# A change to a kernel

A Trainium2 kernel in raw Bass. Each change is traced through the code before it is run; then its result is given, and at the end why.

## The inputs

From the reference program:

~~~python
D_MODEL = 1024
BATCH = 1
SEQ = 512
DEPTH = 1
CTX_LEN = 256
GRID_W = 64
N_MIXERS = 3
ALPHA = (2 * DEPTH) ** 0.25
BETA = (8 * DEPTH) ** -0.25
LN_EPS = 1e-6
RMS_EPS = 1e-6
N_MOD = 6
FFN_HIDDEN = -(-8 * D_MODEL // (3 * 256)) * 256
POOL_WINDOWS = (2, 4, 8, 16)
N_POOL_GROUPS = len(POOL_WINDOWS)
POOL_GROUP_DIM = D_MODEL // N_POOL_GROUPS
HGRN_HEAD_DIM = 128
HGRN_HEADS = D_MODEL // HGRN_HEAD_DIM
HGRN_CHUNK = 64
NA_HEAD_DIM = 64
NA_HEADS = D_MODEL // NA_HEAD_DIM
NA_ROWS = 8
NA_COLS = 16
NA_QBLOCK = 16
NA_KBAND = 32
N_POOL_LAYERS = len(range(0, DEPTH, N_MIXERS))
N_HGRN_LAYERS = len(range(1, DEPTH, N_MIXERS))
N_NA_LAYERS = len(range(2, DEPTH, N_MIXERS))
DEPTH_2 = 2
N_MIXERS_2 = 2
N_MLA_LAYERS = (DEPTH_2 + 1) // N_MIXERS_2
N_HYENA_LAYERS = DEPTH_2 // N_MIXERS_2
MLA_HEADS = 8
QK_NOPE_DIM = 128
QK_ROPE_DIM = 64
V_HEAD_DIM = 128
Q_LORA_RANK = 384
KV_LORA_RANK = 256
MLA_IN_DIM = Q_LORA_RANK + KV_LORA_RANK + QK_ROPE_DIM
ROPE_THETA = 10000.0
def setup_inputs(seed=0):
    out = dict(first_inputs(seed))
    for name, value in second_inputs(seed + 1).items():
        if name != "x":
            out[name + "_2"] = value
    return out
def setup_inputs(seed=0):
    import zlib
    import numpy as np
    out = dict(_drawn_inputs(seed))
    spreads = {}
    factors = {'pool_scale': 8.0,
     'mla_g_q_2': 8.0,
     'mla_g_kv_2': 8.0,
     'hy_freq_2': 3.381,
     'ln2_g_2': 2.762,
     'hy_d_bias_2': 2.853,
     'ln2_b_2': 5.025}
    for name, (base, spread) in spreads.items():
        noise = np.random.default_rng([zlib.crc32(name.encode()), seed]).standard_normal(out[name].shape)
        drawn = base * np.exp(spread * noise) if base else spread * noise
        out[name] = __import__('jax').numpy.asarray(drawn.astype(out[name].dtype))
    for name, factor in factors.items():
        out[name] = (out[name] * factor).astype(out[name].dtype)
    return out
~~~

## The kernel

This version passes the check below. Parts that the changes do not touch are left out, as marked.

~~~python
import math
from contextlib import ExitStack
import numpy as np
import concourse.bass as bass
from concourse import mybir
F32 = mybir.dt.float32
F32R = mybir.dt.float32r
I32 = mybir.dt.int32
ACT = mybir.ActivationFunctionType
ALU = mybir.AluOpType
AX_X = mybir.AxisListType.X
P = 128
T = 512
D = 1024
KD = D // P
FF = 2816
KF = FF // P
# ... lines 18 to 20 left out
KQ, KKV = RQ // P, RKV // P
# ... lines 22 to 37 left out
for _name, _n in (("c", KD), ("mod_b", 48), ("ln_g0", KD), ("ln_b0", KD), ("ln_g1", KD), ("ln_b1", KD),
# ... lines 39 to 56 left out
class Signals:
    def __init__(self, new):
        self.w_landed = [new("w_landed_even"), new("w_landed_odd")]
        self.w_hi = new("w_hi")
        self.w_lo = new("w_lo")
        self.w_used = new("w_used")
        self.params_in = new("params_in")
        self.x_in = new("x_in")
        self.hy_small_in = new("hy_small_in")
        self.fw_out_in = new("fw_out_in")
        self.dft_in = new("dft_in")
        self.const_in = new("const_in")
        self.ident_in = new("ident_in")
        self.consts_made = new("consts_made")
        self.dve_self = new("dve_self")
        self.act_self = new("act_self")
        self.pool_self = new("pool_self")
        self.silu_c = new("silu_c")
        self.mlp = new("mlp")
        self.sin_arg = new("sin_arg")
        self.hid = new("hid")
        self.dft_hi = new("dft_hi")
        self.dft_lo = new("dft_lo")
# ... lines 80 to 86 stand in the diff
        self.flt_lo_pool = new("flt_lo_pool")
        self.flt_lo_dve = new("flt_lo_dve")
        self.spectrum = new("spectrum")
        self.odd_copied = new("odd_copied")
        self.bfly = new("bfly")
        self.spec_out = new("spec_out")
        self.affine = new("affine")
        self.pool_in = new("pool_in")
        self.x_scaled = new("x_scaled")
        self.narrow = new("narrow")
        self.diff = new("diff")
        self.diff_hi = new("diff_hi")
        self.diff_lo_pool = new("diff_lo_pool")
        self.diff_lo_dve = new("diff_lo_dve")
        self.x_ready = new("x_ready")
        self.x_sum = new("x_sum")
        self.ln_mean = new("ln_mean")
        self.ln_centred = new("ln_centred")
        self.ln_square = new("ln_square")
# ... lines 106 to 192 left out
class Buffers:
    def __init__(self, nc, ctx):
        self.ps = ctx.enter_context(nc.psum_tensor("ps", [P, 8, 512], F32))
        low = -(-nc.sbuf_base // 64) * 64
        sb = Place(nc, low)
# ... lines 198 to 204 left out
        self.MOD = sb("mod_x", [P, 48])
        self.icnt = sb("pool_1_over_count", [P, 4, 2 * PAD])
        self.AFF = sb("affine", [P, 7, 2, KD])
        self.ident = sb("identity", [P, P])
        self.mean_w = sb("mean_weights", [P, P])
        self.lead_w = sb("lead_weights", [P, P])
        self.ones = sb("ones", [P, P])
        self.stat = sb("stat", [P, 4, 4])
        self.x_sum = sb("x_sum", [P, T])
        self.minus_half = sb("minus_half", [P, 4])
        norm_at = sb.at
        sb = Place(nc, norm_at)
        self.sq = sb("n_squares", [P, 4, T])
        self.sq_sum = sb("n_sum_of_squares", [P, T])
        self.val = sb("n_values", [P, KD, T])
        stage_at = sb.at
        sb = Place(nc, stage_at)
        self.HH = sb("f_hidden_hi", [P, KF, T], F32R)
        self.HL = sb("f_hidden_lo", [P, KF, T], F32R)
        self.CA = sb("f_value", [P, 2, T])
        self.CG = sb("f_gate", [P, 2, T])
# ... lines 226 to 234 stand in the diff
        self.fsd = sb("fw_out_sum_diff", [P, 2, 2, D])
        self.hidn = sb("filter_hidden", [P, T])
        self.red = sb("sin_turns", [HY_W, T])
        self.decay = sb("decay", [P, 4, D])
        self.flt = sb("filter_taps", [P, 4, T])
        self.odd = sb("odd_spectrum", [P, 2, T])
        self.kspec = sb("filter_spectra", [P, 2, 4, T])
        assert sb.at <= nc.sbuf_usable_end
        self.fwo = self.X[0:HY_W, :, :].rearrange("p (o d h) t -> p o d (h t)", o=2, d=2)
        self.tabr = self.WR[:, :, :].rearrange("p s (b m) -> p (s b) m", m=P)
        self.tabh, self.tabl = (t[:, 4:8, :].rearrange("p k (b m) -> p (k b) m", m=P) for t in (self.AH, self.AL))
        self.flh, self.fll = self.AH[:, 0:4, :], self.AL[:, 0:4, :]
        sb = Place(nc, stage_at)
        self.hx = sb("pool_in", [P, KD, T + 2 * PAD])
        sb = Place(nc, norm_at)
        self.sums_n = sb("pool_sums_narrow", [P, 4, T + 2 * PAD])
        self.scratch_n = sb("pool_scratch_narrow", [P, 1, T + 2 * PAD])
        self.scratch_w = sb("pool_scratch_wide", [P, 2, T + 2 * PAD])
        self.edge = sb("pool_edges", [P, 4, PAD])
        assert sb.at <= stage_at
        sb = Place(nc, stage_at + 4 * KD * (T + 2 * PAD))
        self.df = sb("pool_diff", [P, KD, T])
        sb = Place(nc, norm_at)
        self.QH = sb("q_hi", [P, 6, T], F32R)
        self.QL = sb("q_lo", [P, 6, T], F32R)
        sb.at = max(sb.at, stage_at)
# ... lines 261 to 282 left out
        sb = Place(nc, heads_at)
# ... lines 284 to 286 left out
        sb = Place(nc, norm_at)
# ... lines 288 to 290 left out
        sb.at = max(sb.at, stage_at)
# ... lines 292 to 296 left out
        sb = Place(nc, y_at)
# ... lines 298 to 304 left out
    def par_all(self, name):
        at, n = PARAMS[name]
        return self.PV[:, at:at + n]
    def mod(self, i):
        return self.MOD[:, 8 * i:8 * i + 8]
    def norms(self):
        AFF, par_all = self.AFF, self.par_all
        return (
            (EPS_1, (AFF[:, 1, 0, :], AFF[:, 1, 1, :]), (AFF[:, 2, 0, :], AFF[:, 2, 1, :])),
            (EPS_1, (par_all("ln_g1"), par_all("ln_b1")), (ALPHA_2, AFF[:, 3, 1, :])),
            (EPS_2, (par_all("a_g0"), par_all("a_b0")), (ALPHA_2, AFF[:, 4, 1, :])),
            (EPS_2, (par_all("f_g0"), par_all("f_b0")), (ALPHA_2, AFF[:, 5, 1, :])),
            (EPS_2, (par_all("a_g1"), par_all("a_b1")), (ALPHA_2, AFF[:, 6, 1, :])),
            (EPS_2, None, (par_all("f_g1"), par_all("f_b1"))),
        )
MC = 3
N_TRANSFERS = 16
# ... lines 322 to 338 left out
    def mark(self, instruction):
        instruction.then_inc(self.sem, 1)
        self.n += 1
        return self.n
def tensor_program(PE, B, S):
    ps, AH, AL = B.ps, B.AH, B.AL
    def mm3(o, lh, ll, rh, rl, start, stop, **kw):
        PE.matmul(o, lh, rh, start=start, stop=False, **kw)
        PE.matmul(o, lh, rl, start=False, stop=False, **kw)
        return PE.matmul(o, ll, rh, start=False, stop=stop, **kw)
# ... lines 349 to 370 left out
    def filters():
# ... lines 372 to 382 left out
            for q in range(4):
                ins = PE.matmul(ps[:, q, :], B.hidn[:, q * P:(q + 1) * P],
                                B.fsd[:, kind, order, n * 512:(n + 1) * 512], start=True, stop=True)
            ins.then_inc(S.taps, 1)
        def transforms(v):
            kind = v % 2
            PE.wait_ge(S.dft_lo, 1)
            PE.wait_ge(S.bfly, 4 * v) if v else None
            for group, (f, parity) in enumerate(DFT_GROUPS):
                bank = 5 if parity else 4 + 2 * f
                if group == 3:
                    PE.wait_ge(S.odd_copied, 2 * v + 1)
                for k in range(2):
                    b = dft_block(kind, parity, k, f)
                    q = 2 * parity + k
                    if q % 2:
                        PE.wait_ge(S.flt_lo_dve, 2 * v + q // 2 + 1)
                    else:
                        PE.wait_ge(S.flt_lo_pool, 2 * v + q // 2 + 1)
# ... lines 402 to 414 stand in the diff
        taps(0)
        for v in range(8):
# ... lines 417 to 424 stand in the diff
        for cc in range(2):
            wh, wl = chunk(cc)
            for g2 in range(2):
                g = 2 * cc + g2
                if g < 2:
                    PE.wait_ge(S.diff_lo_pool, 2 * g + 2)
                else:
                    PE.wait_ge(S.diff_lo_dve, 2 * g - 2)
                for m in range(2):
                    if g == 3:
                        PE.wait_ge(S.x_ready, m + 1)
                    for k in range(2):
                        b = (g2 * 2 + m) * 2 + k
                        ins = mm3(ps[:, POOL_BANKS[2 * g + m], :], wh[:, b, :], wl[:, b, :], AH[:, 2 * g + k, :],
                                  AL[:, 2 * g + k, :], k == 0, k == 1)
            ins.then_inc(S.w_used, 1)
    def columns(slot, data, start):
        for q in range(4):
            ins = PE.matmul(ps[:, 7, 4 * slot + q:4 * slot + q + 1], data[:, q * P:(q + 1) * P], B.mean_w[:, 0:1],
                            start=(start and q == 0), stop=False, skip_group_check=True)
        return ins
    def inverse_rows_of(i, bank):
        PE.wait_ge(S.ln_power, i + 1)
        for q in range(4):
            ins = PE.matmul(ps[:, bank, q * P:(q + 1) * P], B.stat[:, 1, q:q + 1].broadcast_to([P, P]),
# ... lines 450 to 484 left out
    def ffn(f, i):
# ... lines 486 to 489 left out
        for j in range(1, KF):
# ... lines 491 to 495 left out
            elif conv is None:
# ... lines 497 to 507 left out
        after = i + 1
        for m in range(KD):
            if m >= 2:
                PE.wait_ge(S.x_ready, 8 * after + m - 1)
            for k in range(KF):
# ... lines 513 to 517 left out
                if (m, k) == (LEAD, 4):
                    leading_mean(after)
# ... lines 520 to 523 left out
                elif k == KF - 1:
                    ins.then_inc(S.down_done, 1)
    def attention():
        base = FIRST_CHUNK["mla_in"]
        def sum_squares(m):
            bank, first = (6, m == 0) if m < KQ else (7, m == KQ)
            PE.wait_ge(S.lat_sq, m + 1)
            for q in range(4):
                ins = PE.matmul(ps[:, bank, q:q + 1], B.sq2[:, m % 2, q * P:(q + 1) * P], B.ones[:, 0:1],
                                start=(first and q == 0), stop=(m in (KQ - 1, KQ + KKV - 1)), skip_group_check=True)
            ins.then_inc(S.lat_sum, 1)
        def inverse_rows(g):
            PE.wait_ge(S.rms_power, g + 1)
            PE.wait_ge(S.lat, 4 * g + 1)
            for q in range(4):
                ins = PE.matmul(ps[:, 4 * g, q * P:(q + 1) * P], B.stat[:, 2 * g + 1, q:q + 1].broadcast_to([P, P]),
# ... lines 540 to 558 left out
        for g in range(N_GROUPS):
# ... lines 560 to 595 left out
            slot = (c + 5) % 2
            for q in range(4):
# ... lines 598 to 602 left out
                for k in range(KKV):
                    ins = mm3(ps[:, 4 + q, :], AH[:, KQ + k, cols], AL[:, KQ + k, cols],
                              B.WH[:, slot, k * T:(k + 1) * T], B.WL[:, slot, k * T:(k + 1) * T],
# ... lines 606 to 641 left out
    def hyena():
# ... lines 643 to 649 left out
        def turn_z(half):
# ... lines 651 to 659 left out
            for q in range(4):
                for m in range(4):
                    zt_ = B.U[:, 4 * n + m, :].rearrange("p (t two) -> p two t", two=2)
                    src = zt_[:, q // 2, (q % 2) * P:(q % 2 + 1) * P]
                    ins = PE.transpose(ps[:, 4 + q, m * P:(m + 1) * P], src, B.ident[:, :])
                ins.then_inc(S.z_turned, 1)
        def forward(half, f):
            first = 4 if f == 0 else 0
# ... lines 668 to 671 left out
            for kind in range(2):
                for parity in range(2):
                    for k in range(2):
                        b = dft_block(kind, parity, k, f)
                        ins = mm3(ps[:, first + 2 * kind + parity, :], B.FH[:, b, :], B.FL[:, b, :],
# ... lines 677 to 717 left out
    norm(1)
    attention()
    norm(2)
    ffn(1, 2)
    norm(3)
    hyena()
    norm(4)
    ffn(2, 4)
    norm(5)
def product_slot(B, s):
    slot = s % 3
    return (B.YH[:, slot], B.YL[:, slot]) if slot < 2 else (B.AH[:, 0:4, :], B.AL[:, 0:4, :])
def scalar_program(SC, B, S):
    ps, X, AH = B.ps, B.X, B.AH
    def w_hi(c):
        if c >= N_CHUNKS:
            return
        if c >= 2:
            SC.wait_ge(S.w_used, c - 1)
# ... lines 737 to 744 stand in the diff
            SC.activation(B.hidn[0:HY_W, :], B.flt[0:HY_W, 0, :], ACT.Sin).then_inc(S.hid, 1)
            if layer == 0:
                SC.wait_ge(S.dft_in, 16)
                SC.activation(B.tabh[:, :, :], B.tabr, ACT.Copy).then_inc(S.dft_hi, 1)
        for v in range(8):
            for q in range(4):
                SC.wait_ge(S.decayed, 4 * v + q + 1)
                if v:
                    SC.wait_ge(S.spectrum, 4 * v)
                SC.activation(B.flh[:, q, :], B.flt[:, q, :], ACT.Copy).then_inc(S.flt_hi, 1)
            for f, group in ((0, 1), (1, 4)):
                SC.wait_ge(S.spectrum, 4 * v + group)
                if v:
                    SC.wait_ge(S.bfly, 4 * v)
                SC.activation(B.odd[:, f, :], ps[:, 5, :], ACT.Copy).then_inc(S.odd_copied, 1)
            if v % 4 == 3:
                order = v // 4
                SC.wait_ge(S.bfly, 4 * v + 4)
                for f in range(2):
                    SC.dma_start(B.spectra[order, 1, f], B.kspec[:, f, :, :]).then_inc(S.spec_out, 16)
    def pooling():
# ... lines 766 to 768 left out
        for at, k in enumerate(POOL_ORDER):
            SC.wait_ge(S.pool_in, at + 1)
            SC.activation(X[:, k, :], X[:, k, :], ACT.Copy, scale=ALPHA_1).then_inc(S.x_scaled, 1)
# ... lines 772 to 787 left out
    def norm(i):
# ... lines 789 to 806 left out
        for k in range(KD + 1):
            if k < KD:
                SC.wait_ge(S.ln_scaled, 8 * i + k + 1)
                SC.activation(AH[:, k, :], B.val[:, k, :], ACT.Identity,
                              bias=to_a[1][:, k:k + 1]).then_inc(S.ln_hi, 1)
            if k and not own_gain:
                SC.activation(X[:, k - 1, :], B.val[:, k - 1, :], ACT.Identity, scale=keep[0],
                              bias=keep[1][:, k - 1:k]).then_inc(S.ln_keep, 1)
        if own_gain:
            for k in range(KD):
                SC.wait_ge(S.ln_scaled_x, k + 1)
                SC.activation(X[:, k, :], X[:, k, :], ACT.Identity,
                              bias=keep[1][:, k:k + 1]).then_inc(S.ln_keep, 1)
    def ffn(f):
        up, down, conv = FFNS[f]
        layer = f - 1
        base = FIRST_CHUNK[up]
        def first(j):
            c, u = base + 2 * j, j % 2
            SC.wait_ge(S.w_used, c + 1)
# ... lines 827 to 832 stand in the diff
                    SC.wait_ge(S.hidden, KF * f + j - 1)
                SC.activation(B.CA[:, u, :], ps[:, 2 * u, :], ACT.Copy,
                              scale=B.par(conv, 3 * j + 1)).then_inc(S.cv_mid, 1)
        def second(j):
            c, u = base + 2 * j + 1, j % 2
            if conv is None:
                return
            SC.wait_ge(S.w_used, c + 1)
            SC.activation(B.CG[:, u, :], ps[:, 2 * u + 1, :], ACT.Copy,
                          scale=B.par(conv, 3 * KF + 3 * j + 1)).then_inc(S.cv_mid, 1)
            SC.wait_ge(S.cv_done, 44 * layer + 2 * j + 2)
            SC.activation(B.CG[:, u, :], B.CG[:, u, :], ACT.Silu).then_inc(S.gate, 1)
        w_hi(base + 2)
        first(0)
        for j in range(1, KF):
            w_hi(base + 2 * j + 1)
            second(j - 1)
            w_hi(base + 2 * j + 2)
            first(j)
        second(KF - 1)
        base = FIRST_CHUNK[down]
        for k in range(KF):
# ... lines 855 to 858 left out
            elif k + 1 == 19:
                square(2 * f + 1, 5)
            elif k + 1 == 21:
# ... lines 862 to 870 left out
    def attention():
# ... lines 872 to 892 left out
        for g in range(N_GROUPS):
            c = base + 6 * g
            def exponent(h, q):
# ... lines 896 to 899 left out
                SC.activation(B.PB[:, q, :], ps[:, q, :], ACT.Exp, bias=B.sm[:, q, 1:2], scale=SM_SCALE,
                              accum_out=B.sm[:, q, 2:3]).then_inc(S.exped, 1)
# ... lines 902 to 937 left out
    def hyena():
        base = FIRST_CHUNK["hy_in"]
        def mid(m):
            SC.wait_ge(S.w_used, base + m + 1)
            SC.activation(B.U[:, m, :], ps[:, m % 4, :], ACT.Copy,
                          scale=B.par("hy_short", 3 * m + 1)).then_inc(S.branch_mid, 1)
# ... lines 944 to 965 left out
        def prod_hi(half, f):
            s = 2 * half + f
            high, _ = product_slot(B, s)
            for i, (part, dst) in enumerate(PRODUCT_SUMS):
# ... lines 970 to 972 left out
                SC.activation(high[:, part, :], X[:, dst, :], ACT.Copy).then_inc(S.prod_hi, 1)
# ... lines 974 to 1005 left out
def gpsimd_program(GP, B, S):
    own = Chain(S.pool_self)
    def w_lo(c):
        GP.wait_ge(S.w_hi, c + 1)
        GP.tensor_tensor(B.WL[:, c % 2, :], B.WR[:, c % 2, :], f32(B.WH[:, c % 2, :]),
                         ALU.subtract).then_inc(S.w_lo, 1)
    def w_los(name, skip=0):
        n = dict(STREAM)[name]
        for c in range(FIRST_CHUNK[name] + skip, FIRST_CHUNK[name] + n):
            w_lo(c)
    def power(row):
        return GP.tensor_tensor(B.stat[:, row + 1, :], B.stat[:, row, :], B.minus_half[:, :], ALU.pow)
    def filters():
        cleared = own.mark(GP.memset(B.fsd[:, :, :, :], 0.0))
        GP.wait_ge(S.fw_out_in, 16)
        GP.wait_ge(S.pool_self, cleared)
        GP.tensor_tensor(B.fsd[0:HY_W, 0, :, :], B.fwo[:, :, 0], B.fwo[:, :, 1], ALU.add).then_inc(S.fw_sums, 1)
        GP.tensor_tensor(B.fsd[0:HY_W, 1, :, :], B.fwo[:, :, 0], B.fwo[:, :, 1], ALU.subtract).then_inc(S.fw_sums, 1)
        GP.wait_ge(S.dft_hi, 1)
        GP.tensor_tensor(B.tabl[:, :, :], B.tabr, f32(B.tabh[:, :, :]), ALU.subtract).then_inc(S.dft_lo, 1)
        for v in range(8):
            for q in (0, 2):
                GP.wait_ge(S.flt_hi, 4 * v + q + 1)
                GP.tensor_tensor(B.fll[:, q, :], B.flt[:, q, :], f32(B.flh[:, q, :]),
# ... lines 1030 to 1036 stand in the diff
        for k in range(4):
            w = POOL_WINDOWS[k // 2]
            GP.wait_ge(S.pool_in, POOL_ORDER.index(k) + 1)
            bufs = (B.scratch_n[:, 0, :], B.sums_n[:, k, :])
            steps = w.bit_length() - 1
            src, lo, hi, width, at = B.hx[:, k, :], 1, 0, 2, steps % 2
            low_edge, high_edge = 1, L
            while True:
                if done is not None:
                    GP.wait_ge(S.pool_self, done)
                dst = bufs[at % 2]
                ins = GP.tensor_tensor(dst[:, low_edge:high_edge], src[:, low_edge - lo:high_edge - lo],
                                       src[:, low_edge + hi:high_edge + hi], ALU.add)
                if width == w:
                    ins.then_inc(S.narrow, 1)
                    break
                done = own.mark(ins)
                src, lo, hi = dst, width // 2, width // 2
                low_edge, high_edge = low_edge + lo, high_edge - hi
                width, at = 2 * width, at + 1
            GP.wait_ge(S.narrow, k + 1)
        for k in range(4):
            GP.wait_ge(S.diff_hi, 2 * k + 1)
            if k == 0:
                GP.wait_ge(S.spectrum, 32)
            GP.tensor_tensor(B.AL[:, k, :], B.df[:, k, :], f32(B.AH[:, k, :]), ALU.subtract).then_inc(S.diff_lo_pool, 1)
        w_lo(1)
        w_lo(2)
    def norm(i):
        if i == 0:
            w_lo(FIRST_CHUNK[AFTER_NORM[i]] + 1)
        GP.wait_ge(S.ln_stat, i + 1)
# ... lines 1069 to 1078 left out
    def attention():
# ... lines 1080 to 1082 left out
        GP.wait_ge(S.rms_var, 1)
# ... lines 1084 to 1086 left out
        GP.wait_ge(S.rms_var, 2)
# ... lines 1088 to 1091 left out
    def hyena():
        w_los("hy_in", 2)
        w_lo(FIRST_CHUNK["hy_out"])
        def minus_products(half, f):
            s = 2 * half + f
            GP.wait_ge(S.minus_part, 2 * s + 2)
            GP.wait_ge(S.filter_in, 16 * (s + 1))
            if s == 0:
                GP.wait_ge(S.x_spilled, 16 * KD)
            own.mark(GP.tensor_tensor(B.X[:, 6, :], B.X[:, 2, :], B.KS[:, 1, :], ALU.mult))
            t = own.mark(GP.tensor_tensor(B.X[:, 7, :], B.X[:, 3, :], B.KS[:, 3, :], ALU.mult))
            GP.wait_ge(S.pool_self, t)
            GP.tensor_tensor(B.X[:, 6, :], B.X[:, 6, :], B.X[:, 7, :], ALU.subtract).then_inc(S.v_cos, 1)
            own.mark(GP.tensor_tensor(B.X[:, 2, :], B.X[:, 2, :], B.KS[:, 3, :], ALU.mult))
            t = own.mark(GP.tensor_tensor(B.X[:, 3, :], B.X[:, 3, :], B.KS[:, 1, :], ALU.mult))
            GP.wait_ge(S.pool_self, t)
            GP.tensor_tensor(B.X[:, 2, :], B.X[:, 2, :], B.X[:, 3, :], ALU.add).then_inc(S.v_sin, 1)
# ... lines 1109 to 1126 left out
def vector_program(VE, B, S):
    ps, X, AH, AL = B.ps, B.X, B.AH, B.AL
    own = Chain(S.dve_self)
    def after(t):
        VE.wait_ge(S.dve_self, t)
    def reduced(arg, turns):
        after(own.mark(VE.tensor_scalar(turns, arg, INV_2PI, ROUND, ALU.mult, ALU.add)))
        after(own.mark(VE.tensor_scalar(turns, turns, ROUND, None, ALU.subtract)))
        for part in (PI2_A, PI2_B, PI2_C):
            after(own.mark(VE.scalar_tensor_tensor(out=arg, in0=turns, scalar=-part, in1=arg,
                                                   op0=ALU.mult, op1=ALU.add)))
        return VE.tensor_scalar(arg, arg, PI_LOW, -PI_LOW, ALU.min, ALU.max)
    def filters():
        VE.memset(B.ones[:, :], 1.0).then_inc(S.consts_made, 1)
        VE.memset(B.minus_half[:, :], -0.5).then_inc(S.consts_made, 1)
        VE.memset(B.mean_w[:, :], 1.0 / D).then_inc(S.consts_made, 1)
        VE.memset(B.lead_w[:, :], 1.0 / (LEAD * P)).then_inc(S.consts_made, 1)
        VE.memset(B.hidn[:, :], 0.0).then_inc(S.consts_made, 1)
        VE.wait_ge(S.hy_small_in, 48)
        for layer in range(3):
            VE.wait_ge(S.mlp, layer + 1)
            arg = B.flt[0:HY_W, 0, :]
            at = 2 * HY_W
            after(own.mark(VE.tensor_scalar(arg, ps[0:HY_W, 0, :], B.fws[:, at + layer:at + layer + 1],
                                            B.fws[:, at + 3:at + 4], ALU.add, ALU.mult)))
            reduced(arg, B.red[:, :]).then_inc(S.sin_arg, 1)
        def decays(v):
            n = v % 4 // 2
            VE.wait_ge(S.taps, v + 1)
            if v:
                VE.wait_ge(S.flt_lo_pool, 2 * v)
                VE.wait_ge(S.flt_lo_dve, 2 * v)
            else:
                VE.wait_ge(S.hid, 3)
            for q in range(4):
# ... lines 1162 to 1185 stand in the diff
        for v in range(8):
            kind = v % 2
            for q in (1, 3):
                VE.wait_ge(S.flt_hi, 4 * v + q + 1)
                VE.tensor_tensor(B.fll[:, q, :], B.flt[:, q, :], f32(B.flh[:, q, :]),
                                 ALU.subtract).then_inc(S.flt_lo_dve, 1)
            modulate(2 * v)
            if v < 7:
                decays(v + 1)
            for f in range(2):
                VE.wait_ge(S.odd_copied, 2 * v + f + 1)
                VE.wait_ge(S.spectrum, 4 * v + (2, 3)[f])
                if kind == 0 and f == 0 and v:
                    VE.wait_ge(S.spec_out, 32 * (v // 2))
                VE.tensor_tensor(B.kspec[:, f, 2 * kind, :], ps[:, 4 + 2 * f, :], B.odd[:, f, :],
                                 ALU.add).then_inc(S.bfly, 1)
                VE.tensor_tensor(B.kspec[:, f, 2 * kind + 1, :], ps[:, 4 + 2 * f, :], B.odd[:, f, :],
# ... lines 1203 to 1210 stand in the diff
        after(own.mark(VE.tensor_tensor(AFF[:, 1, 1, :], par_all("ln_b0"), AFF[:, 1, 1, :], ALU.mult)))
        own.mark(VE.tensor_tensor(AFF[:, 1, 1, :], AFF[:, 1, 1, :], B.mod(3), ALU.add))
        own.mark(VE.tensor_tensor(AFF[:, 0, 1, :], B.mod(2), par_all("pool_scale"), ALU.mult))
        own.mark(VE.tensor_scalar(AFF[:, 2, 0, :], par_all("ln_g0"), ALPHA_1, None, ALU.mult))
        for row, b, alpha in ((2, "ln_b0", ALPHA_1), (3, "ln_b1", ALPHA_2), (4, "a_b0", ALPHA_2),
                              (5, "f_b0", ALPHA_2)):
            own.mark(VE.tensor_scalar(AFF[:, row, 1, :], par_all(b), alpha, None, ALU.mult))
        after(own.n)
        VE.tensor_scalar(AFF[:, 6, 1, :], par_all("a_b1"), ALPHA_2, None, ALU.mult).then_inc(S.affine, 1)
    def pooling():
        hx, df, edge = B.hx, B.df, B.edge
        own.mark(VE.memset(hx[:, :, 0:PAD], 0.0))
        after(own.mark(VE.memset(hx[:, :, PAD + T:], 0.0)))
        VE.wait_ge(S.x_in, 16 * KD)
        VE.wait_ge(S.affine, 1)
        for k in POOL_ORDER:
            VE.tensor_scalar(hx[:, k, PAD:PAD + T], X[:, k, :], B.AFF[:, 0, 0, k:k + 1], B.MOD[:, k:k + 1],
                             ALU.mult, ALU.add).then_inc(S.pool_in, 1)
        def wide(k):
# ... lines 1230 to 1232 left out
            src, lo, hi, width, at = hx[:, k, :], 1, 0, 2, steps % 2
            low_edge, high_edge = 1, L
            while True:
                dst = B.scratch_w[:, at % 2, :]
                t = own.mark(VE.tensor_tensor(dst[:, low_edge:high_edge], src[:, low_edge - lo:high_edge - lo],
                                              src[:, low_edge + hi:high_edge + hi], ALU.add))
                after(t)
                if width == w:
                    return dst
                src, lo, hi = dst, width // 2, width // 2
                low_edge, high_edge = low_edge + lo, high_edge - hi
                width, at = 2 * width, at + 1
        def difference(k, total):
# ... lines 1246 to 1252 left out
            after(own.n)
            for side, (cols, at) in enumerate(sides):
                ins = VE.tensor_tensor(df[:, k, cols], edge[:, 2 * (k // 4) + side, :], hx[:, k, at], ALU.subtract)
                if side == 0:
                    after(own.mark(ins))
# ... lines 1258 to 1267 left out
        for cc in range(2):
            VE.wait_ge(S.w_used, cc + 1)
            for m in range(4 * cc, 4 * cc + 4):
                VE.wait_ge(S.x_scaled, POOL_ORDER.index(m) + 1)
                VE.scalar_tensor_tensor(out=X[:, m, :], in0=ps[:, POOL_BANKS[m], :], scalar=B.AFF[:, 0, 1, m:m + 1],
                                        in1=X[:, m, :], op0=ALU.mult, op1=ALU.add).then_inc(S.x_ready, 1)
    def norm(i):
# ... lines 1275 to 1279 left out
        if i == 0:
# ... lines 1281 to 1284 left out
            VE.tensor_scalar(var, ps[:, 7, 0:4], eps, None, ALU.add).then_inc(S.ln_stat, 1)
        else:
# ... lines 1287 to 1289 left out
            after(own.mark(VE.tensor_copy(sums, ps[:, 7, 0:8])))
            after(own.mark(VE.tensor_tensor(d2, B.stat[:, 3, :], B.stat[:, 3, :], ALU.mult)))
            VE.scalar_tensor_tensor(out=var, in0=B.stat[:, 2, :], scalar=eps, in1=d2, op0=ALU.add,
# ... lines 1293 to 1297 left out
        def scaled(k, columns, dst):
            return VE.scalar_tensor_tensor(out=dst, in0=X[:, k, :], scalar=columns[:, k:k + 1], in1=ps[:, 3, :],
                                           op0=ALU.mult, op1=ALU.mult)
        def low(k):
            VE.wait_ge(S.ln_hi, 8 * i + k + 1)
            VE.scalar_tensor_tensor(out=AL[:, k, :], in0=B.val[:, k, :], scalar=bias[:, k:k + 1],
                                    in1=f32(AH[:, k, :]), op0=ALU.add, op1=ALU.subtract).then_inc(S.ln_lo, 1)
        early = 0 if i == 0 else 4
        for k in range(KD + 1):
            if k < KD:
                if i:
                    after(marks[k])
# ... lines 1310 to 1314 left out
            elif k > early and to_a is not None:
# ... lines 1316 to 1319 left out
    def gather(i, done, banks, factor=None):
        def add(m):
            VE.wait_ge(*done(m))
            return VE.scalar_tensor_tensor(out=X[:, m, :], in0=ps[:, banks[m], :],
                                           scalar=1.0 if factor is None else factor[:, m:m + 1], in1=X[:, m, :],
                                           op0=ALU.mult, op1=ALU.add).then_inc(S.x_ready, 1)
        def add_square(k):
# ... lines 1327 to 1329 left out
            VE.tensor_tensor(B.sq_sum[:, :], B.sq[:, 0, :] if k == 1 else B.sq_sum[:, :], B.sq[:, k % 4, :],
                             ALU.add).then_inc(S.sq_added, 1)
        VE.wait_ge(S.ln_keep, 8 * i)
        for m in range(LEAD):
            add(m)
            if m:
                VE.wait_ge(S.x_ready, 8 * i + m + 1)
                if m > 1:
                    after(total)
                ins = VE.tensor_tensor(B.x_sum[:, :], X[:, 0, :] if m == 1 else B.x_sum[:, :], X[:, m, :], ALU.add)
# ... lines 1340 to 1350 left out
        after(own.n)
        add(5)
        for k in range(1, 6):
            add_square(k)
        add(6)
        VE.wait_ge(S.x_ready, 8 * i + 7)
        partial = own.mark(VE.tensor_tensor(B.x_sum[:, :], X[:, 5, :], X[:, 6, :], ALU.add))
        add_square(6)
        add(7)
        VE.wait_ge(S.x_ready, 8 * i + 8)
        after(partial)
        VE.tensor_tensor(B.x_sum[:, :], B.x_sum[:, :], X[:, 7, :], ALU.add).then_inc(S.y_sum, 1)
        add_square(7)
    def conv_taps(dst, bank, name, k):
        after(own.mark(VE.scalar_tensor_tensor(out=dst[:, 1:T], in0=ps[:, bank, 0:T - 1], scalar=B.par(name, k),
                                               in1=dst[:, 1:T], op0=ALU.mult, op1=ALU.add)))
        return VE.scalar_tensor_tensor(out=dst[:, 0:T - 1], in0=ps[:, bank, 1:T], scalar=B.par(name, k + 2),
                                       in1=dst[:, 0:T - 1], op0=ALU.mult, op1=ALU.add)
    def ffn(f, i):
# ... lines 1370 to 1372 left out
        def first(j):
# ... lines 1374 to 1377 left out
        def second(j):
# ... lines 1379 to 1390 left out
            after(own.mark(VE.tensor_copy(B.HH[:, j, :], B.HF[:, u, :])))
            VE.tensor_tensor(B.HL[:, j, :], B.HF[:, u, :], f32(B.HH[:, j, :]), ALU.subtract).then_inc(S.hidden_lo, 1)
        if f == 0:
            VE.wait_ge(S.spec_out, 128)
        first(0)
        for j in range(1, KF):
            second(j - 1)
            first(j)
# ... lines 1399 to 1402 left out
    def attention():
# ... lines 1404 to 1406 left out
        after(own.mark(VE.tensor_copy(angle, B.posi)))
        after(own.mark(VE.tensor_scalar(angle, angle, B.rc[:, 0:1], None, ALU.mult)))
        reduced(angle, B.turns).then_inc(S.rope_angle, 1)
        VE.wait_ge(S.rope_angle, 1)
        after(own.mark(VE.scalar_tensor_tensor(out=B.turns, in0=angle, scalar=-1.0, in1=angle,
                                               op0=ALU.mult, op1=ALU.max)))
        VE.tensor_scalar(B.turns, B.turns, -1.0, math.pi / 2, ALU.mult, ALU.add).then_inc(S.rope_turns, 1)
        def rms(g, rank, summed):
            VE.wait_ge(S.lat_sum, summed)
            VE.tensor_scalar(B.stat[:, 2 * g, :], ps[:, 6 + g, 0:4], 1.0 / rank, EPS_RMS,
                             ALU.mult, ALU.add).then_inc(S.rms_var, 1)
# ... lines 1418 to 1428 left out
        def rotated(bank, src, dst_hi, dst_lo, read):
            VE.tensor_tensor(B.W1[:, :], B.sinv[:, :], ps[:, bank, :], ALU.mult).then_inc(read[0], 1)
            VE.wait_ge(S.cosine, 1)
            after(own.mark(VE.tensor_tensor(src, src, B.cosv[:, :], ALU.mult)))
            VE.wait_ge(*read)
            after(own.mark(VE.tensor_tensor(src, src, B.W1[:, :], ALU.add)))
            after(own.mark(VE.tensor_copy(dst_hi, src)))
            return VE.tensor_tensor(dst_lo, src, f32(dst_hi), ALU.subtract)
        rms(0, RQ, KQ)
        VE.wait_ge(S.sine, 1)
        after(own.mark(VE.tensor_scalar(B.sinv[:, :], B.sinv[:, :], B.rc[:, 1:2], None, ALU.mult)))
# ... lines 1440 to 1446 left out
        for g in range(N_GROUPS):
            def top(h, q):
                at = 16 * g + 4 * h + q
                VE.wait_ge(S.scored, at + 1)
                after(own.mark(VE.tensor_reduce(sm[:, q, 0:1], ps[:, q, :], AX_X, ALU.max)))
                VE.tensor_scalar(sm[:, q, 1:2], sm[:, q, 0:1], -SM_SCALE, None, ALU.mult).then_inc(S.top, 1)
            def divide(h, q):
                VE.wait_ge(S.exped, 16 * g + 4 * h + q + 1)
                after(own.mark(VE.reciprocal(sm[:, q, 3:4], sm[:, q, 2:3])))
# ... lines 1456 to 1492 left out
    def hyena():
# ... lines 1494 to 1499 left out
        for t, (h_, l_) in enumerate(((B.FH, B.FL), (B.IH, B.IL))):
            VE.wait_ge(S.tables_in, 32)
            after(own.mark(VE.tensor_copy(flat(h_), B.raw_tabs[:, t, :])))
# ... lines 1503 to 1510 left out
        def butterfly(half, f):
# ... lines 1512 to 1522 left out
            VE.tensor_tensor(X[:, 0, :], ps[:, bk, :], X[:, 4, :], ALU.add).then_inc(S.plus_part, 1)
            VE.tensor_tensor(X[:, 1, :], ps[:, bk + 2, :], X[:, 5, :], ALU.add).then_inc(S.plus_part, 1)
        def products(half, f):
# ... lines 1526 to 1530 left out
            after(own.mark(VE.tensor_tensor(X[:, 5, :], X[:, 1, :], KS[:, 2, :], ALU.mult)))
            own.mark(VE.tensor_tensor(X[:, 4, :], X[:, 4, :], X[:, 5, :], ALU.subtract))
            own.mark(VE.tensor_tensor(X[:, 0, :], X[:, 0, :], KS[:, 2, :], ALU.mult))
            after(own.mark(VE.tensor_tensor(X[:, 1, :], X[:, 1, :], KS[:, 0, :], ALU.mult)))
            VE.tensor_tensor(X[:, 0, :], X[:, 0, :], X[:, 1, :], ALU.add).then_inc(S.filter_read, 1)
            _, low = product_slot(B, s)
            VE.wait_ge(S.filter_read, s + 1)
            for dst, x1, x2, op, v in ((1, 4, 6, ALU.add, S.v_cos), (5, 4, 6, ALU.subtract, S.v_cos),
                                       (3, 0, 2, ALU.add, S.v_sin), (7, 0, 2, ALU.subtract, S.v_sin)):
                VE.wait_ge(v, s + 1)
                VE.tensor_tensor(X[:, dst, :], X[:, x1, :], X[:, x2, :], op).then_inc(S.prod, 1)
            for i, (part, dst) in enumerate(PRODUCT_SUMS):
                VE.wait_ge(S.prod_hi, 4 * s + i + 1)
                high, _ = product_slot(B, s)
                VE.tensor_tensor(low[:, part, :], X[:, dst, :], f32(high[:, part, :]),
# ... lines 1546 to 1549 left out
        def gates(half):
            order, n = divmod(half, 2)
            view = lambda ap: ap.rearrange("p (t two) -> p two t", two=2)
            for m in range(4):
# ... lines 1554 to 1556 left out
                VE.scalar_tensor_tensor(out=view(z), in0=view(z), scalar=B.par("hy_d", 8 * order + 4 * n + m),
                                        in1=y, op0=ALU.mult, op1=ALU.add).then_inc(S.back_read, 1)
# ... lines 1559 to 1583 left out
    norm(0)
    ffn(0, 0)
    norm(1)
    attention()
    norm(2)
    ffn(1, 2)
    norm(3)
    hyena()
    norm(4)
    ffn(2, 4)
    norm(5)
def sync_program(SP, B, S, a, out):
    def fetch(c):
        if c >= 2:
            SP.wait_ge(S.w_lo, c - 1)
        SP.dma_start(B.WR[:, c % 2, :], a["w_stream"][c]).then_inc(S.w_landed[c % 2], 16)
    def fetches(low, high):
        for c in range(low, high):
            fetch(c)
# ... lines 1603 to 1612 stand in the diff
    SP.dma_start(B.icnt[:, :, :], a["inv_count"]).then_inc(S.const_in, 16)
    SP.dma_start(B.ident[:, :], a["identity"]).then_inc(S.ident_in, 16)
    for order in range(2):
        for t in range(8 * order, 8 * order + 8):
            modulation(t)
        SP.wait_ge(S.bfly, 16 * order + 8)
        for f in range(2):
            SP.dma_start(a["spectra"][order, 0, f], B.kspec[:, f, :, :]).then_inc(S.spec_out, 16)
    SP.wait_ge(S.fw_sums, 2)
    for k in range(KD):
        SP.dma_start(B.X[:, k, :], a["xT"][k * P:(k + 1) * P, :]).then_inc(S.x_in, 16)
    SP.wait_ge(S.dft_lo, 1)
    base = FIRST_CHUNK["mla_in"]
    fetches(0, base + 4)
    SP.wait_ge(S.ln_shift, 1)
    SP.dma_start(B.swap[:, :], a["rope_swap"]).then_inc(S.rope_in, 16)
    SP.dma_start(B.rc[:, :], a["rope_consts"]).then_inc(S.rope_in, 16)
    SP.dma_start(B.posi, a["positions"].broadcast_to([P, T])).then_inc(S.rope_in, 16)
    base_h = FIRST_CHUNK["hy_in"]
    fetches(base + 4, base_h + 6)
    SP.wait_ge(S.ln_shift, 3)
    for t, name in enumerate(("dft_fwd", "dft_inv")):
        SP.dma_start(B.raw_tabs[:, t, :], a[name].rearrange("p a b -> p (a b)")).then_inc(S.tables_in, 16)
    SP.wait_ge(S.ln_keep, 32)
    for k in range(KD):
        SP.dma_start(a["x_spill"][k], B.X[:, k, :]).then_inc(S.x_spilled, 16)
    base_o = FIRST_CHUNK["hy_out"]
    fetches(base_h + 6, base_o + 2)
    SP.wait_ge(S.spec_out, 128)
    for s in range(8):
        if s:
            SP.wait_ge(S.filter_read, s)
            SP.wait_ge(S.v_sin, s)
        else:
            SP.wait_ge(S.ln_lo, 32)
        half, f = divmod(s, 2)
        SP.dma_start(B.KS[:, :, :], a["spectra"][half // 2, half % 2, f]).then_inc(S.filter_in, 16)
    SP.wait_ge(S.prod_lo, 32)
    SP.wait_ge(S.x_spilled, 16 * KD)
    for k in range(KD):
        SP.dma_start(B.X[:, k, :], a["x_spill"][k]).then_inc(S.x_back, 16)
    fetches(base_o + 2, N_CHUNKS)
    for k in range(KD):
        SP.wait_ge(S.ln_keep, 40 + k + 1)
        SP.dma_start(out[k * P:(k + 1) * P, :], B.X[:, k, :]).then_inc(S.stored, 16)
    SP.wait_ge(S.stored, 16 * KD)
def build_program(nc, a, out):
    with ExitStack() as ctx:
        S = Signals(lambda name: ctx.enter_context(nc.semaphore("s_" + name)))
        B = Buffers(nc, ctx)
        B.spectra = a["spectra"]
# ... lines 1664 to 1670 left out
def shape_constants():
# ... lines 1672 to 1690 left out
    deltas = np.abs(np.linspace(math.log(0.3) / 1e-2, math.log(1.5) / 1e-2, D, dtype=f32))
# ... lines 1692 to 1703 left out
    return {
        "dft_fwd": fwd, "dft_inv": inv, "hy_z": np.ascontiguousarray(z[order].T),
        "decay": np.ascontiguousarray(decay[order].reshape(4, P, D).transpose(1, 0, 2)),
        "inv_count": np.ascontiguousarray(np.broadcast_to(np.array(counts, f32), (P, 4, 2 * PAD))),
        "rope_consts": rope, "rope_swap": swap, "identity": np.eye(P, dtype=f32),
    }
def columns(v):
    return np.asarray(v).reshape(-1, P).T
def by_output_tile(w):
    k, m = w.shape
    return w.reshape(k // P, P, m // P, P).transpose(2, 1, 0, 3).reshape(m // P, P, k)
def down_blocks(w):
    blocks = w.reshape(KF, P, KD, P).transpose(2, 0, 1, 3).reshape(KF, KD, P, P)
    return blocks.transpose(0, 2, 1, 3).reshape(KF, P, CHUNK)
def weight_stream(i):
    parts = []
    pw = i["pool_w"][0].reshape(2, 2, 2, P, 2, P)
    parts.append(pw.transpose(0, 3, 1, 4, 2, 5).reshape(2, P, CHUNK))
    w = by_output_tile(i["ffn_w_in"][0])
    parts.append(w.reshape(2, KF, P, CHUNK).transpose(1, 0, 2, 3).reshape(2 * KF, P, CHUNK))
# ... lines 1724 to 1726 left out
    uq = i["mla_w_uq_2"][0].reshape(KQ, P, HEADS, NOPE + ROPE)
    ukv = i["mla_w_ukv_2"][0].reshape(KKV, P, HEADS, NOPE + VD)
    for g in range(N_GROUPS):
        hs = slice(4 * g, 4 * g + 4)
        nope = uq[:, :, hs, :NOPE].reshape(KQ, P, 2, 2, P).transpose(2, 1, 3, 0, 4).reshape(2, P, 2 * KQ * P)
        rope = uq[:, :, hs, NOPE:].reshape(KQ, P, 2, P).transpose(2, 1, 0, 3).reshape(2, P, KQ * P)
# ... lines 1733 to 1736 left out
        parts.append(ukv[:, :, hs, :NOPE].transpose(1, 2, 0, 3).reshape(1, P, CHUNK))
        parts.append(ukv[:, :, hs, NOPE:].transpose(1, 0, 2, 3).reshape(1, P, CHUNK))
    parts.append(by_output_tile(i["mla_w_o_2"][0]))
    def conv_ffn(layer):
        w = by_output_tile(i["ffn_w_up_2"][layer])
        parts.append(w.reshape(2, KF, P, CHUNK).transpose(1, 0, 2, 3).reshape(2 * KF, P, CHUNK))
# ... lines 1743 to 1747 left out
    out = np.concatenate(parts, axis=0)
    assert out.shape == (N_CHUNKS, P, CHUNK), out.shape
    return out
def taps(w):
    return w.reshape(3, -1, P).transpose(2, 1, 0).reshape(P, -1)
def lay_out(i):
    cols = {
        "c": columns(i["c"][0]), "mod_b": columns(i["mod_b"][0]),
        "ln_g0": columns(i["ln_g"][0, 0]), "ln_b0": columns(i["ln_b"][0, 0]),
        "ln_g1": columns(i["ln_g"][0, 1]), "ln_b1": columns(i["ln_b"][0, 1]),
        "pool_scale": columns(i["pool_scale"][0]), "g_q": columns(i["mla_g_q_2"][0]),
        "g_kv": columns(i["mla_g_kv_2"][0]), "hy_short": taps(i["hy_w_short_2"][0]),
        "hy_d": columns(i["hy_d_bias_2"][0]), "conv0": taps(i["ffn_w_conv_2"][0]),
        "conv1": taps(i["ffn_w_conv_2"][1]),
    }
    for layer in range(2):
        for key, name in (("a", "ln1"), ("f", "ln2")):
            cols[f"{key}_g{layer}"] = columns(i[f"{name}_g_2"][layer])
            cols[f"{key}_b{layer}"] = columns(i[f"{name}_b_2"][layer])
# ... lines 1767 to 1773 stand in the diff
        "hy_small": np.ascontiguousarray(np.concatenate(
            [i["hy_fw2_2"][0], i["hy_fw3_2"][0]] +
            [i[n][0][:, None] for n in ("hy_fb1_2", "hy_fb2_2", "hy_fb3_2", "hy_freq_2")], axis=1)),
        "hy_fw_out": np.ascontiguousarray(i["hy_fw_out_2"][0].reshape(HY_W, 2, 2, D)),
    }
    arrays.update(shape_constants())
    return arrays
def kernel(**inputs):
    import concourse.bacc as bacc
    from concourse.bass_utils import run_bass_kernel_spmd
    arrays = lay_out({k: np.asarray(v) for k, v in inputs.items()})
    nc = bacc.Bacc("TRN2", target_bir_lowering=False, num_devices=1)
    aps = {n: nc.dram_tensor(f"in_{n}", v.shape, mybir.dt.from_np(v.dtype), kind="ExternalInput").ap()
           for n, v in arrays.items()}
    aps["spectra"] = nc.dram_tensor("spectra", (2, 2, 2, P, 4, T), F32, kind="Internal").ap()
    aps["x_spill"] = nc.dram_tensor("x_spill", (KD, P, T), F32, kind="Internal").ap()
    out = nc.dram_tensor("out_x", (D, T), F32, kind="ExternalOutput").ap()
    build_program(nc, aps, out)
    result = run_bass_kernel_spmd(nc, [{f"in_{n}": v for n, v in arrays.items()}], core_ids=[0])
    return np.ascontiguousarray(result.results[0]["out_x"].T)[None]
~~~

## The check

Each version is built for the chip and then run in the instruction-level simulator with its race detector on. The run must end, and the outputs must be finite and agree with the reference within bounds. A version can fail by a data race, a semaphore race, a deadlock, NaN or inf, wrong values, a read of memory that it has not written, or a refusal by the build. The simulator fills memory that was never written with NaN and refuses most reads of bytes that still belong to an earlier tile.

## Change 1, to the kernel above

~~~diff
--- before.py
+++ after.py
@@ -80,7 +80,7 @@
         self.fw_sums = new("fw_sums")
         self.mod_in = [new(f"mod_in{i}") for i in range(4)]
         self.mod_used = new("mod_used")
-        self.mod_summed = new("mod_summed")
+        self.row_in = new("row_in")
         self.taps = new("taps")
         self.decayed = new("decayed")
         self.flt_hi = new("flt_hi")
@@ -226,9 +226,8 @@
         self.HF = sb("f_hidden", [P, 2, T])
         top = sb.at
         sb = Place(nc, norm_at)
-        self.MW = sb("mod_ring", [P, 4, KD, MC * P])
-        self.macc = sb("mod_sums", [P, 2, MC * P])
-        self.sc = sb("silu_c", [P, KD])
+        self.MW = sb("mod_ring", [P, 4, MC, D])
+        self.c_row = sb("silu_c_row", [P, D])
         self.zt = sb("positions_features", [HY_EMB, T])
         self.fw1 = sb("fw1", [HY_EMB, HY_W])
         self.fws = sb("fw23_bias_freq", [HY_W, 2 * HY_W + 4])
@@ -402,13 +401,6 @@
                     ins = mm3(ps[:, bank, :], B.tabh[:, b, :], B.tabl[:, b, :], B.flh[:, q, :], B.fll[:, q, :],
                               k == 0, k == 1)
                 ins.then_inc(S.spectrum, 1)
-        def mod_sum(t):
-            PE.wait_ge(S.mod_used, t + 1)
-            for i in range(MC):
-                col = t * MC + i
-                ins = PE.matmul(ps[:, 7, col:col + 1], B.macc[:, t % 2, i * P:(i + 1) * P], B.ones[:, 0:1],
-                                start=True, stop=True)
-            ins.then_inc(S.mod_summed, 1)
         PE.wait_ge(S.hid, 3)
         PE.wait_ge(S.fw_sums, 2)
         PE.wait_ge(S.consts_made, 5)
@@ -417,8 +409,6 @@
             if v < 7:
                 taps(v + 1)
             transforms(v)
-            mod_sum(2 * v)
-            mod_sum(2 * v + 1)
     def pooling():
         PE.wait_ge(S.bfly, 32)
         PE.wait_ge(S.affine, 1)
@@ -737,8 +727,8 @@
         SC.wait_ge(S.w_landed[c % 2], 16 * (c // 2 + 1))
         SC.activation(B.WH[:, c % 2, :], B.WR[:, c % 2, :], ACT.Copy).then_inc(S.w_hi, 1)
     def filters():
-        SC.wait_ge(S.params_in, 16)
-        SC.activation(B.sc[:, :], B.par_all("c"), ACT.Silu).then_inc(S.silu_c, 1)
+        SC.wait_ge(S.row_in, 16)
+        SC.activation(B.c_row[:, :], B.c_row[:, :], ACT.Silu).then_inc(S.silu_c, 1)
         SC.wait_ge(S.consts_made, 5)
         for layer in range(3):
             SC.wait_ge(S.sin_arg, layer + 1)
@@ -827,6 +817,8 @@
             if conv is None:
                 if j >= 2:
                     SC.wait_ge(S.hidden, j - 1)
+                elif j == 0:
+                    SC.wait_ge(S.spec_out, 128)
                 SC.activation(B.CG[:, u, :], ps[:, 2 * u, :], ACT.Silu).then_inc(S.gate, 1)
             else:
                 if j >= 2:
@@ -1030,7 +1022,7 @@
                                  ALU.subtract).then_inc(S.flt_lo_pool, 1)
     def pooling():
         w_lo(0)
-        GP.wait_ge(S.mod_summed, N_TRANSFERS)
+        GP.wait_ge(S.mod_used, N_TRANSFERS)
         GP.wait_ge(S.affine, 1)
         L = T + 2 * PAD
         done = None
@@ -1162,24 +1154,16 @@
                 VE.tensor_tensor(B.flt[:, q, :], ps[:, q, :], B.decay[:, q, n * 512:(n + 1) * 512],
                                  ALU.mult).then_inc(S.decayed, 1)
         def modulate(first):
-            last = [0, 0]
-            for k in range(KD):
-                for slot in range(2):
-                    t = first + slot
-                    src, dst = B.MW[:, t % 4, k, :], B.macc[:, slot, :]
-                    if k == 0:
-                        VE.wait_ge(S.mod_in[t % 4], 16 * (t // 4 + 1))
-                        if t >= 2:
-                            VE.wait_ge(S.mod_summed, t - 1)
-                        ins = VE.tensor_scalar(dst, src, B.sc[:, 0:1], None, ALU.mult)
-                    else:
-                        after(last[slot])
-                        ins = VE.scalar_tensor_tensor(out=dst, in0=src, scalar=B.sc[:, k:k + 1], in1=dst,
-                                                      op0=ALU.mult, op1=ALU.add)
-                    if k == KD - 1:
+            for t in (first, first + 1):
+                VE.wait_ge(S.mod_in[t % 4], 16 * (t // 4 + 1))
+                for i in range(MC):
+                    src, m = B.MW[:, t % 4, i, :], t * MC + i
+                    ins = VE.tensor_tensor_reduce(out=src, in0=src, in1=B.c_row[:, :], scale=1.0, scalar=0.0,
+                                                  op0=ALU.mult, op1=ALU.add, accum_out=B.MOD[:, m:m + 1])
+                    if i == MC - 1:
                         ins.then_inc(S.mod_used, 1)
                     else:
-                        last[slot] = own.mark(ins)
+                        own.mark(ins)
         VE.wait_ge(S.const_in, 32)
         VE.wait_ge(S.silu_c, 1)
         decays(0)
@@ -1203,8 +1187,9 @@
                                  ALU.subtract).then_inc(S.bfly, 1)
     def affine():
         AFF, par_all = B.AFF, B.par_all
-        VE.wait_ge(S.mod_summed, N_TRANSFERS)
-        after(own.mark(VE.tensor_tensor(B.MOD[:, :], ps[:, 7, 0:48], par_all("mod_b"), ALU.add)))
+        VE.wait_ge(S.mod_used, N_TRANSFERS)
+        after(own.n)
+        after(own.mark(VE.tensor_tensor(B.MOD[:, :], B.MOD[:, :], par_all("mod_b"), ALU.add)))
         own.mark(VE.tensor_scalar(AFF[:, 0, 0, :], B.mod(1), 1.0, None, ALU.add))
         after(own.mark(VE.tensor_scalar(AFF[:, 1, 1, :], B.mod(4), 1.0, None, ALU.add)))
         own.mark(VE.tensor_tensor(AFF[:, 1, 0, :], par_all("ln_g0"), AFF[:, 1, 1, :], ALU.mult))
@@ -1603,10 +1588,11 @@
     def modulation(t):
         if t >= 4:
             SP.wait_ge(S.mod_used, t - 3)
-        SP.dma_start(B.MW[:, t % 4, :, :], a["mod_w"][t]).then_inc(S.mod_in[t % 4], 16)
+        SP.dma_start(B.MW[:, t % 4, :, :], a["mod_t"][t]).then_inc(S.mod_in[t % 4], 16)
     SP.dma_start(B.PV[:, :], a["params"]).then_inc(S.params_in, 16)
     for dst, name in ((B.zt, "hy_z"), (B.fw1, "hy_fw1"), (B.fws, "hy_small")):
         SP.dma_start(dst[:, :], a[name]).then_inc(S.hy_small_in, 16)
+    SP.dma_start(B.c_row[:, :], a["c_row"].broadcast_to([P, D])).then_inc(S.row_in, 16)
     SP.dma_start(B.fwo, a["hy_fw_out"]).then_inc(S.fw_out_in, 16)
     SP.dma_start(B.tabr, a["dft_fwd"]).then_inc(S.dft_in, 16)
     SP.dma_start(B.decay[:, :, :], a["decay"]).then_inc(S.const_in, 16)
@@ -1767,7 +1753,8 @@
     arrays = {
         "params": np.ascontiguousarray(np.concatenate([cols[n] for n in PARAMS], axis=1)),
         "xT": np.ascontiguousarray(i["x"][0].T),
-        "mod_w": np.ascontiguousarray(i["mod_w"][0].reshape(KD, P, 16, 3 * P).transpose(2, 1, 0, 3)),
+        "mod_t": np.ascontiguousarray(i["mod_w"][0].T.reshape(N_TRANSFERS, MC, P, D).transpose(0, 2, 1, 3)),
+        "c_row": np.ascontiguousarray(i["c"]),
         "w_stream": weight_stream(i),
         "positions": np.ascontiguousarray(i["positions_2"]),
         "hy_fw1": np.ascontiguousarray(i["hy_fw1_2"][0]),
~~~

### Trace

1. Hunks in order.
   - Signals: `mod_summed` goes and `row_in` comes.
   - Buffers: `MW` becomes [P,4,3,1024]; `macc` and `sc` go; `c_row` [P,1024] comes.
   - PE: `mod_sum` and its two calls go, with its bank 7 columns 0..47, `wait_ge(S.mod_used, t + 1)` and its increment.
   - ACT filters: the wait on `params_in` is replaced by one on `row_in`, and Silu runs in place on `c_row`.
   - ACT ffn: `first(0)` gains `wait_ge(S.spec_out, 128)`.
   - GpSimd pooling waits on `mod_used` instead of `mod_summed`.
   - DVE `modulate`: `tensor_tensor_reduce` into `B.MOD` columns.
   - DVE `affine`: waits on `mod_used` and `after(own.n)`, then adds `mod_b` to `MOD`.
   - SP: `mod_t` transfers and a `c_row` broadcast. Host: the `mod_t` and `c_row` arrays.

2. Layout. The old `MW` is 4·8·384·4 = 49152 B per partition, and the new one is 4·3·1024·4 = 49152 B. `macc`+`sc` took 3072+64 = 3136 B, each buffer being rounded up to 64 B, and `c_row` is 4096 B, so everything behind moves up by 960 B. Relative to `norm_at`, taking HY_W = 64, the new `kspec` ends at 49152+4096+2048+256+576+16384+2048+2048+16384+8192+4096+16384 = 121664. The FFN arrangement starts at 26624 and ends at 26624+90112+8192+4096 = 129024. The filter phase therefore stays below a peak that already exists, and space is not the fault.

3. Does the shift create a new overlap? `CA` is at 116736..120832 and `CG` at 120832..124928. The old `kspec` ended at 120704, below `CG`; the new end of 121664 reaches 832 B into `CG[:,0,:]`. ACT writes that slot first at j=0. Spectra stores read `kspec`: four from SP and four from ACT, eight times 16 = 128. The new `SC.wait_ge(S.spec_out, 128)` demands all of them, which closes this overlap. The DVE side has its own wait of 128 before `first(0)`.

4. Deadlock from that wait? ACT issued its last stores in filters at v=7 after bfly 32. SP issues its second pair after bfly 24, which needs v=5 of the DVE loop. Nothing in those chains needs FFN work, so 128 arrives.

5. Data mapping. `mod_w[0].T` is [6144,1024], reshaped to (16,3,128,1024) and transposed to (16,128,3,1024). Transfer t, index i, partition p holds output (3t+i)·128+p. That goes to column m = 3t+i, matching `columns(mod_b)` and `mod(i)`. For t=0 the columns are 0,1,2; t=7 gives 21,22,23; t=15 gives 45,46,47. The contraction runs along all 1024 features with `c_row` in natural order. The values agree with the old product.

6. Operands of the reduction. `src` is [P,1024] in SBUF, `c_row` is [P,1024], and the accumulator is one fp32 column. All start at partition 0. The output is the same pattern as `in0`, an elementwise overwrite in a two-input op, which has no 2×_2P mode. No PSUM operand is involved. Nothing here gives a reason to refuse it.

7. Ring reuse. For t=4, SP waits `mod_used` ≥ 1, raised by i=2 of t=0. The i=0 and i=1 instructions touched other thirds of slot 0 and raised only `dve_self`. Is their completion implied? The DVE queue is strict FIFO, and the Trainium skill, in its VectorE page, says the next op does not start until the pipe empties, but it warns that this is not a data-visibility fence for a same-engine read-after-write. The passing PE code relies on one increment for four matmuls in `taps`, yet PE order is stated separately. This remains a possible race, not a certain one. GpSimd's `mod_used` ≥ 16 before it writes `sums_n` over `MW` has the same shape. In `affine`, `after(own.n)` covers the earlier MOD columns.

8. `c_row` readiness. The DMA increments `row_in` by 16, ACT waits 16, writes Silu and raises `silu_c`; DVE waits `silu_c` ≥ 1 before `modulate`. Written and ordered. `df` later covers `c_row`, but DVE writes it after its own reads are waited on through `own.n` and `mod_used`.

9. Removed PE block. Its waits were `mod_used` ≥ t+1. Bank 7 now has no filter-phase writer, and `affine` no longer reads it. PE pooling still waits `bfly` 32 and `affine` 1. The transforms keep `dft_lo`, `bfly`, `odd_copied` and `flt_lo`. Nothing printed depended on the lost pacing.

10. Removed ACT wait. `SC.wait_ge(S.params_in, 16)` preceded the read of `par_all("c")`. Through `silu_c` it also told DVE that `PV` had landed. Who needs `PV` next? In `affine`, `VE.tensor_tensor(B.MOD[:, :], B.MOD[:, :], par_all("mod_b"), ALU.add)`, followed by `ln_g0`, `ln_b0`, `pool_scale`, `ln_b1` and others.

11. Which waits does DVE hold before that? They are `hy_small_in` 48, `mlp`, `const_in` 32, `silu_c` 1, `taps`, `flt_hi`, `flt_lo`, `hid`, `mod_in`, `odd_copied`, `spectrum`, `spec_out`, `mod_used` and its own `dve_self`. None is `params_in`. `silu_c` now rests on `row_in`, a different transfer. SP issues `params` first and waits for it nowhere printed before this point. ACT's printed filters have no other `params_in` wait, and neither do GpSimd's. Some PE filter lines are left out, so an edge there cannot be read; the printed PE waits do not name it.

12. Does issue order on SP close it? `params` is issued ahead of `c_row` and all `mod_t` transfers. The Trainium skill's page on DMA bandwidth and descriptors states that completion is not FIFO per issuing engine, and that the ordering available is the DMA's own completion semaphore. Counts on `row_in` or `mod_in` say nothing of `PV`. In time the transfer probably lands long before `affine`, so the values would likely be right and no NaN appear, but the DMA write of `PV` and the DVE read are unordered.

13. Forecast. The layout, the spectra wait and the arithmetic hold. The certain gap on the printed lines is the DMA write of `PV` against DVE's `mod_b` read in `affine`, an edge lost together with the `params_in` wait. The step 7 reuse is a weaker suspicion of the same class. The race detector is expected to report a data race.

Verdict before the run: it fails with a data race (chance of passing: 10 in 100).

### Result

The version passed the check. It also gave the right result on a Trainium2 chip.

## Why change 1 passed

A near version failed with a data race:

~~~text
RaceCondition: Single-core race (core 0)
WRITE(f_gate_72) without proper synchronization with prior op READ(filter_spectra_85) that updates s_spec_out to 128, but this WRITE only waited on s_spec_out >= 96. The prior op is SDMA packets on HWDGE queue of Activation (qActDynamicHW) engines 0,1,2,3,4,5,6,7,8,9,10,11,12,13,14,15 (#3 on engine 0).
Prior Instruction I-9320 : ACT DMACopy out=[dt.float32@spectra_set+1835008:[[2048, 128], [1, 2048]]] in=[dt.float32@filter_spectra_85_set+2048:[[4096, 128], [1, 2048]]] queue=qActDynamicHW mode=Copy oob_is_err=True cce_op=AluOpType.bypass single_packet=False ant_dge_precooked=True  update:S[s_spec_out]+=16
[cut]
~~~

From that version to this one:

~~~diff
--- before.py
+++ after.py
@@ -818,4 +818,6 @@
                 if j >= 2:
                     SC.wait_ge(S.hidden, j - 1)
+                elif j == 0:
+                    SC.wait_ge(S.spec_out, 128)
                 SC.activation(B.CG[:, u, :], ps[:, 2 * u, :], ACT.Silu).then_inc(S.gate, 1)
             else:
~~~

The riskiest place is the new layout. If `HY_W` is 64, replacing 3136 bytes of `macc` and `sc` with a 4096-byte `c_row` moves `kspec` up 960 bytes, ending 121664 past `norm_at` instead of 120704. `CG` starts at 120832, so the last 832 bytes of `kspec` lie under `CG[:,0,:]`, which ACT writes at j=0.

The near version lacked `SC.wait_ge(S.spec_out, 128)` there. Its message names the write of `f_gate` against the last store's read of `filter_spectra`: offset 1835008 is order 1, half 1, f=1. Only 96 was known, likely through DVE's `VE.wait_ge(S.spec_out, 32 * (v // 2))` at v=6. Having issued the store does not order ACT behind its reads. All eight stores give 128, so the line closes it.

The lost `params_in` edge likely holds by a skill-page rule: a DMA's semaphore increment lands only after every earlier write from that SDMA engine. `params` precedes `c_row` and every `mod_t` transfer on the SP queue, and each spans 128 partitions, hence all 16 engines. A full `row_in` or `mod_in` therefore implies that `PV` has landed. The pass and the chip result agree, though neither isolates this rule.

The trace in hindsight. Step 12 went wrong: "Counts on `row_in` or `mod_in` say nothing of `PV`". It took "not FIFO per issuing engine" without the page's condition. The page's counterexample is a later transfer on one engine after an earlier one on 16. Here `B.PV[:, :]`, `a["c_row"].broadcast_to([P, D])` and `B.MW[:, t % 4, :, :]` all have 128 as their slowest dimension, so each uses the same 16 engines, and the increment is strongly ordered after earlier writes. Step 13 inherits the error: the `row_in` and `mod_in` waits carry the order. Step 11 is correct that none of DVE's waits is `params_in`.

Step 7 left a "possible race" open. DVE is a strict FIFO, so the i=2 increment likely follows the reads and writes of i=0 and i=1; the race detector reported nothing there. The empty pipe cannot carry the argument, since the page says that a next op that is not held starts earlier. The page's warning concerns a following DVE read with no semaphore, not a waiter on a completion increment. Steps 2 and 3 found the real overlap and its closing line.

To carry over. When a change drops a DMA's own wait, check whether a later waited DMA from the same queue uses every SDMA engine the first one used, since its strongly ordered increments then cover the earlier writes. When buffers grow in one phase's layout, recount their ends against the next phase's buffers and look for a wait on the full count of outstanding stores.
